# Layer with neighbourhood attention, bidirectional mLSTM, mixture of experts and embedding gate

A Trainium2 kernel in Tile, and a series of changes to it. Each change is traced through the code, then its result is given.

The first phase normalises and transposes the input in blocks of 512 tokens, projects it with split high and low operands, and writes queries, keys, values and gates to DRAM scratch tiles such as `q_s`, `qk_s`, `vm_s`, `so_s` and `kn_s`. Neighbourhood attention is a generator, `nas`, whose steps are pulled between projection steps and later between the backward state steps of the mLSTM. That backward loop stores the state of each of 16 chunks in `cb_s`, and a forward loop then mixes both directions, normalises, projects, and computes routing logits. Expert and final phases follow, with results gathered and scattered through DRAM. Tile orders accesses as the code writes them and hands out pool slots, while `manual_schedule` fixes the TensorE program order in the interleaved phases.

## The inputs

The reference program's inputs, by name, type and shape:

~~~text
x: float32 [1, 2048, 1024]
p: float32 [1, 1, 2048, 256]
w_in: float32 [1, 1024, 3600]
b_gate: float32 [1, 16]
conv_w: float32 [1, 5, 1024]
conv_b: float32 [1, 1024]
rpb: float32 [1, 8, 15, 31]
g_na: float32 [1, 512]
g_ml: float32 [1, 512]
w_out: float32 [1, 1024, 1024]
g_mix: float32 [1, 1024]
g_moe: float32 [1, 1024]
w_route_group: float32 [1, 1024, 4]
b_route_group: float32 [1, 4]
w_route_expert: float32 [1, 1024, 32]
b_route_expert: float32 [1, 32]
w_exp_gate: float32 [1, 32, 1024, 512]
w_exp_up: float32 [1, 32, 1024, 512]
w_exp_down: float32 [1, 32, 512, 1024]
g_ple: float32 [1, 1024]
w_ple: float32 [1, 256, 1024]
w_ple_gate: float32 [1, 1024, 1024]
g_final: float32 [1024]
~~~

## The kernel

This version passes the check below. Parts that the changes do not touch are left out, as marked.

~~~python
import math
from contextlib import ExitStack
import concourse.bass as bass
import concourse.tile as tile
from concourse import mybir
from concourse._compat import with_exitstack
F32 = mybir.dt.float32
R32 = mybir.dt.float32r
BF16 = mybir.dt.bfloat16
I32 = mybir.dt.int32
AF = mybir.ActivationFunctionType
OP = mybir.AluOpType
AX = mybir.AxisListType
PSUM = bass.MemoryType.PSUM
DRAM = bass.MemoryType.DRAM
S = 2048
D = 1024
EPS = 1e-6
NEG = -1e30
CONV = 5
def bcast_rows(ap, n, parts=128, off=0):
    return bass.AP(tensor=ap.tensor, offset=ap.offset + off, ap=[[0, parts], [1, n]])
# ... lines 23 to 29 left out
):
# ... lines 31 to 34 left out
    dpool = ctx.enter_context(tc.tile_pool(name="scratch", bufs=1, space=DRAM))
    cpool = ctx.enter_context(tc.tile_pool(name="consts", bufs=1))
    q_s = dpool.tile([8, 128, S], F32, name="q_s")
    kh_s = dpool.tile([8, 64, S], F32, name="kh_s")
    kl_s = dpool.tile([8, 64, S], F32, name="kl_s")
    v_s = dpool.tile([S, 512], F32, name="v_s")
    qk_s = dpool.tile([1024, S], F32, name="qk_s")
    vm_s = dpool.tile([S, 512], F32, name="vm_s")
    so_s = dpool.tile([S, 512], F32, name="so_s")
    N2, N3 = 10, 3
    NB = 32 + N2 + N3
    NOV = 26
    NT = NB + NOV
    y_s = dpool.tile([2 * S + NT * 128, D], F32, name="y_s")
    ji = cpool.tile([128, 128], I32, name="ji")
    nc.gpsimd.iota(ji, pattern=[[1, 128]], base=0, channel_multiplier=-1)
    ident = cpool.tile([128, 128], F32, name="ident")
    nc.vector.tensor_scalar(ident, ji, 0.0, None, op0=OP.is_equal)
    bg = cpool.tile([128, 16], F32, name="bg")
    nc.sync.dma_start(bg, bcast_rows(b_gate, 16))
    g_i = cpool.tile([128, 2, 4, 16], F32, name="g_i")
    g_f = cpool.tile([128, 2, 4, 16], F32, name="g_f")
    def tok(c):
        return slice(c * 128, c * 128 + 128)
    def rsqrt(pool, ss, n, w):
        v = pool.tile([128, w], F32, name="rs_v")
        nc.vector.tensor_scalar(v, ss, -0.5 / n, -0.5 * EPS, op0=OP.mult, op1=OP.add)
        ri = pool.tile([128, w], I32, name="rs_i")
        nc.vector.tensor_scalar(ri, v.bitcast(I32), 0x7fffffff, 1, op0=OP.bitwise_and, op1=OP.logical_shift_right)
        nc.vector.tensor_scalar(ri, ri, -1, 0x5f3759df - (1 << 22), op0=OP.mult, op1=OP.add)
        r = pool.tile([128, w], F32, name="rs_r")
        t = pool.tile([128, w], F32, name="rs_t")
# ... lines 67 to 76 left out
    def rms_scale(pool, src, n, sq):
        ss = pool.tile([128, 1], F32, name="ss")
        nc.scalar.activation(sq, src, AF.Square, accum_out=ss)
        return rsqrt(pool, ss, n, 1)
    def split(hi, lo, src, sc=1.0):
        nc.scalar.activation(hi, src, AF.Copy, scale=sc)
        if sc == 1.0:
            nc.vector.tensor_tensor(lo, src, hi.bitcast(F32), op=OP.subtract)
        else:
            nc.vector.scalar_tensor_tensor(lo, src, sc, hi.bitcast(F32), op0=OP.mult, op1=OP.subtract)
    def sb(stack, name, bufs, side=None):
        return stack.enter_context(tc.tile_pool(name=name, bufs=bufs, side=side, reuse_waits="tile"))
    def psb(stack, name, bufs, side=None):
        return stack.enter_context(tc.tile_pool(name=name, bufs=bufs, space=PSUM, side=side, reuse_waits="tile"))
    RW = 1088
    rp_s = dpool.tile([8, 128, RW], F32, name="rp_s")
    yn_s = dpool.tile([S, 512], F32, name="yn_s")
    nm_s = dpool.tile([128, 128], F32, name="nm_s")
    wi_s = dpool.tile([128, 128], F32, name="wi_s")
    kn_s = dpool.tile([S, 512], F32, name="kn_s")
    cb_s = dpool.tile([16, 128, 516], F32, name="cb_s")
    h_s = dpool.tile([S, D], F32, name="h_s")
    t_s = dpool.tile([S, D], F32, name="t_s")
    ple_s = dpool.tile([S, D], F32, name="ple_s")
    KC0 = (0, 8, 24, 32)
    CT = (0, 1, 1, 2)
    RB = ((0, 0, 12, 0), (8, 4, 16, -4), (16, 12, 16, -4), (24, 20, 12, -4))
    u_c = cpool.tile([128, 8, 16], F32, name="u_c")
    ws_c = cpool.tile([128, 8, 16], F32, name="ws_c")
    gd_c = cpool.tile([128, 8, 16], F32, name="gd_c")
    dcb = cpool.tile([128, 8, 16], F32, name="dcb")
    logit = cpool.tile([128, 16, 36], F32, name="logit")
    rev = cpool.tile([128, 128], F32, name="rev")
    ones = cpool.tile([128, 128], F32, name="ones")
    def gate_prep(gp, gps):
        j2 = gp.tile([128, 128], I32, name="j2", tag="g_b")
# ... lines 113 to 115 left out
        def T(nm, tag=None):
            return gp.tile([128, 128], F32, name=nm, tag=tag or nm)
        def P(shape):
            return gps.tile(shape, F32, name="gps", tag="mm")
        def local(src, nm):
            ps = P([128, 128])
            v = src.rearrange("p d h c -> p (d h c)")
            nc.tensor.matmul(ps[0:64], v[:, 0:64], ident, start=True, stop=True)
            nc.tensor.matmul(ps[64:128], v[:, 64:128], rev, start=True, stop=True)
            t = T(nm)
            nc.vector.tensor_copy(t, ps)
            return t
# ... lines 128 to 150 left out
        cm = gp.tile([128, 1], F32, name="g_cm")
# ... lines 152 to 158 left out
        row = gp.tile([1, 2, 8, 16], F32, name="g_row")
        nc.vector.tensor_copy(row.rearrange("p a b c -> p a (b c)"), pr)
        mrow = gp.tile([1, 8, 17], F32, name="g_mr")
# ... lines 162 to 164 left out
        mp_ = gp.tile([1, 8, 16], F32, name="g_mp")
# ... lines 166 to 170 left out
        mc = gp.tile([128, 1], F32, name="g_mc")
        nc.vector.tensor_copy(mc, pc)
        M = T("g_M", "g_e")
# ... lines 174 to 190 left out
        def turned(src):
            ps = P([128, 128])
            nc.tensor.transpose(ps, src, ident)
            t = gp.tile([128, 128], F32, name="g_t", bufs=2)
            nc.vector.tensor_copy(t, ps)
            return t
# ... lines 197 to 211 left out
    def na_phase(wk, psc):
        v_r = v_s.rearrange("(r c) d -> r c d", c=64)
        qhs, kls = [], []
        for i in range(2):
            qhs.append(wk.tile([128, 512], R32, name=f"qh{i}", bufs=1))
            kls.append(wk.tile([128, 1280], R32, name=f"kl{i}", bufs=1))
            nc.gpsimd.dma_start(qhs[i][64:128, :], na_hot[i])
        gna = wk.tile([128, 512], F32, name="gna", bufs=1)
# ... lines 220 to 223 left out
        def prep(u):
            pr, hg, h, j = units[u]
            K0 = 12 * pr
            if h % 8 == 0 and j == 0:
                for i in range(2):
                    nc.gpsimd.dma_start(kls[i][64:128, :], na_bad[pr])
            if h % 4 == 0 and j == 0:
                vL = []
                for rg in range(5):
                    r_ = K0 + 4 * rg
                    vL.append([])
                    for cb in range(4):
                        t = wk.tile([128, 256], F32, name="vL", tag="vL", bufs=22)
                        nc.sync.dma_start(t, v_r[r_:r_ + 4, KC0[cb]:KC0[cb] + 32, hg * 256:hg * 256 + 256])
                        vL[-1].append(t)
                cur["v"] = vL
                cur["o"] = {}
            if h % 4 == 0:
                cur["o"] = dict(cur["o"])
                cur["o"][j] = wk.tile([128, 4, 256], F32, name="o_all", bufs=3)
            if j == 0:
                kd = wk.tile([128, 1280], R32, name="kd")
                kl = kls[h % 2]
                ksl = slice(K0 * 64, K0 * 64 + 1280)
                kh = kh_s[h, :, ksl]
                nc.gpsimd.dma_start(kd, bass.AP(tensor=kh.tensor, offset=kh.offset,
                                                ap=[[0, 2], [S, 64], [1, 1280]]))
                nc.gpsimd.dma_start(kl[0:64, :], kl_s[h, :, ksl])
                bt = wk.tile([128, 528], F32, name="bt")
                nc.sync.dma_start(bt, bass.AP(tensor=rp_s.tensor, offset=rp_s.offset + h * 128 * RW + 255,
                                              ap=[[RW, 128], [1, 528]]))
                cur["k"] = kd, kl, bt
            r0 = RB[pr * 2 + j][0]
            qt = wk.tile([128, 512], R32, name="qt")
            nc.gpsimd.dma_start(qt, q_s[h, :, r0 * 64:r0 * 64 + 512])
            qh = qhs[j]
            nc.gpsimd.dma_start(qh[0:64, :], q_s[h, 0:64, r0 * 64:r0 * 64 + 512])
            mn = wk.tile([128, 4], F32, name="mn", bufs=3)
            sm = wk.tile([128, 4], F32, name="sm", bufs=3)
            return cur["k"] + (cur["v"], cur["o"][j], qt, qh, mn, sm)
        def score(u, cb, t):
            pr, hg, h, j = units[u]
            kd, kl, bt, vL, o_all, qt, qh, mn, sm = t
            r0, k0, nr, dk = RB[pr * 2 + j]
            n = nr * 32
            rl = k0 - 12 * pr
            kv = kd.rearrange("p (i c) -> p i c", c=64)
            lv = kl.rearrange("p (i c) -> p i c", c=64)
            sc = psc.tile([128, 512], F32, name="sc")
            qc = slice(cb * 128, cb * 128 + 128)
            kc = slice(KC0[cb], KC0[cb] + 32)
            nc.tensor.matmul(sc[:, :n], qt[:, qc], kv[:, rl:rl + nr, kc], start=True, stop=False)
            nc.tensor.matmul(sc[:, :n], qh[:, qc], lv[:, rl:rl + nr, kc], start=False, stop=True)
            pt = wk.tile([128, 512], F32, name="pt", tag="pt", bufs=3)
            b0 = (dk + 4) * 32 + 16 - 8 * CT[cb]
            nc.vector.tensor_tensor_reduce(pt[:, :n], sc[:, :n], bt[:, b0:b0 + n], -1.0, 3e38,
                                           op0=OP.add, op1=OP.min, accum_out=mn[:, cb:cb + 1])
            nc.scalar.activation(pt[:, :n], pt[:, :n], AF.Exp, bias=mn[:, cb:cb + 1], scale=-1.0,
                                 accum_out=sm[:, cb:cb + 1])
            return pt
        def turn_p(u, cb, pt):
            pr, hg, h, j = units[u]
            nch = RB[pr * 2 + j][2] // 4
            tp = psc.tile([128, 4, 128], F32, name="tp")
            for c in range(nch):
                nc.tensor.transpose(tp[:, c, :], pt[:, c * 128:(c + 1) * 128], ident)
            pT = wk.tile([128, 4, 128], F32, name="pT")
# ... lines 291 to 295 left out
        def weigh_v(u, cb, pT, t, po):
# ... lines 297 to 305 left out
            if cb == 3:
                rs = wk.tile([128, 4, 1], F32, name="rs")
                nc.vector.reciprocal(rs[:, :, 0], sm)
                nc.vector.tensor_tensor(o_all[:, :, hc:hc + 64], po, rs.to_broadcast([128, 4, 64]), op=OP.mult)
                if h % 4 == 3:
                    finish(o_all, r0, hg)
        def steps():
            T = {0: prep(0)}
            P, Q, O = {}, {}, {}
            n = len(units) * 4
            for i in range(n + 2):
                u, cb = divmod(i, 4)
                if i < n:
                    P[i] = score(u, cb, T[u])
                    if u + 1 < len(units) and cb == (3 if units[u + 1][0] > units[u][0] else 0):
                        T[u + 1] = prep(u + 1)
                yield
                if 1 <= i <= n:
                    u, cb = divmod(i - 1, 4)
                    Q[i - 1] = turn_p(u, cb, P.pop(i - 1))
                if 2 <= i:
                    u, cb = divmod(i - 2, 4)
                    if cb == 0:
                        O[u] = psc.tile([128, 4, 64], F32, name="po", bufs=1)
                    weigh_v(u, cb, Q.pop(i - 2), T[u], O[u])
                    if cb == 3:
                        del T[u], O[u]
        def finish(o_all, r0, hg):
            ss = wk.tile([128, 4, 4], F32, name="ss_o")
            for cp in range(2):
                sq = wk.tile([128, 8, 64], F32, name="sq_o", tag="pt", bufs=3)
# ... lines 337 to 350 left out
    FILL = 8 * 512
    def drain(g):
        for _ in g:
            pass
    def pull(g, n=1):
        for _ in range(n):
            if next(g, self_) is self_:
                return False
        return True
# ... lines 360 to 362 left out
    with ExitStack() as ph:
# ... lines 364 to 366 left out
        gml = epool.tile([128, 512], F32, name="gml", bufs=1)
        cw = epool.tile([128, CONV, 8], F32, name="cw", bufs=1)
        cb_ = epool.tile([128, 8], F32, name="cb_", bufs=1)
        tail = epool.tile([128, 8, 4], F32, name="tail", bufs=1)
        wpools = []
        def load_w(c0, w, sc=1.0):
            wpool = wpools[-1]
            pieces = []
            for k0 in range(0, 8, 2):
                raw = wpool.tile([128, 2, w], F32, name="w_raw", tag="w_raw", bufs=3)
                nc.sync.dma_start(raw, w_in[k0 * 128:(k0 + 2) * 128, c0:c0 + w].rearrange("(k p) c -> p k c", p=128))
                hi = wpool.tile([128, 2, w], R32, name="w_hi", tag="w_hi")
                lo = wpool.tile([128, 2, w], R32, name="w_lo", tag="w_lo")
# ... lines 380 to 383 left out
        def norm_block(xpool, ptp, b):
            hi = apool.tile([128, 8, 512], R32, name="a_hi", tag="a_hi")
            lo = apool.tile([128, 8, 512], R32, name="a_lo", tag="a_lo")
            aT[b] = (hi, lo)
            for t in range(4):
                r0 = b * 512 + t * 128
                xt = xpool.tile([128, D], F32, name="xt")
                nc.sync.dma_start(xt, x[r0:r0 + 128, :])
                xn = xpool.tile([128, D], F32, name="xn")
                r = rms_scale(xpool, xt, D, xn)
                nc.vector.scalar_tensor_tensor(xn, xt, r, gm, op0=OP.mult, op1=OP.mult)
                for k0 in (0, 4):
                    tp = ptp.tile([128, 4, 128], F32, name="tp")
                    for k in range(4):
                        nc.tensor.transpose(tp[:, k, :], xn[:, (k0 + k) * 128:(k0 + k + 1) * 128], ident)
                    split(hi[:, k0:k0 + 4, t * 128:(t + 1) * 128], lo[:, k0:k0 + 4, t * 128:(t + 1) * 128], tp)
        def group(ps, pairs):
            n = len(pairs)
            cols, c = 0, ps.shape[1]
            for i, (l_, r_) in enumerate(pairs):
                nc.tensor.matmul(ps, l_, r_, start=(i == 0), stop=(i == n - 1))
                cols += c
                if cols >= FILL and i < n - 1:
                    cols = 0
                    yield
        def col_group(W, ct, b):
            hi, lo = aT[b]
            ps = pmm.tile([128, 512], F32, name="mm")
            sl = slice(ct * 128, ct * 128 + 128)
            pairs = []
            for k in range(8):
                wh, wl = (w_[:, k % 2, sl] for w_ in W[k // 2])
                pairs += [(wh, hi[:, k, :]), (wh, lo[:, k, :]), (wl, hi[:, k, :])]
            yield from group(ps, pairs)
            return ps
        def row_group(W, w, b, t):
            hi, lo = aT[b]
            ps = pmm.tile([128, 512], F32, name="mm")
# ... lines 422 to 428 left out
        def do_qk(W, u, b, pool, is_k):
            for ct in range(2):
                h0 = u * 4 + ct * 2
                ps = yield from col_group(W, ct, b)
                eh = pool.tile([128, 512], R32, name="eh")
                el = pool.tile([128, 512], R32, name="el")
# ... lines 435 to 447 left out
        def do_v(W, u, b):
            for t in range(4):
                ps = yield from row_group(W, 256, b, t)
                ev = epool.tile([128, 512], F32, name="ev")
                nc.scalar.activation(ev[:, :256], ps[:, :256], AF.Copy)
                r0 = b * 512 + t * 128
                nc.scalar.dma_start(v_s[r0:r0 + 128, u * 256:u * 256 + 256], ev[:, :256])
                yield
        def do_vog(W, u, b):
            c0 = u * 260
            for t in range(4):
                ps = yield from row_group(W, 260, b, t)
                ev = epool.tile([128, 512], F32, name="ev")
                tt = b * 4 + t
                nv = max(0, min(512 - c0, 260))
                no = max(0, min(1024 - c0, 260)) - nv
                if nv:
                    nc.scalar.activation(ev[:, :nv], ps[:, :nv], AF.Copy)
                    nc.scalar.dma_start(vm_s[tok(tt), c0:c0 + nv], ev[:, :nv])
                if no:
                    oc = c0 + nv - 512
                    eo = ev[:, nv:nv + no]
                    nc.scalar.activation(eo, ps[:, nv:nv + no], AF.Tanh, scale=0.5)
                    nc.vector.scalar_tensor_tensor(eo, eo, 1.0, gml[:, oc:oc + no], op0=OP.add, op1=OP.mult)
                    nc.gpsimd.dma_start(so_s[tok(tt), oc:oc + no], eo)
                if u == 3:
                    gp = ps[:, 244:260].rearrange("p (d i h) -> p d i h", d=2, i=2)
# ... lines 475 to 479 left out
        held = []
        def natural_k(left=0):
            while len(held) > left:
                h, t0, n, acc = held.pop(0)
                for j0 in (0, 512):
                    m = min(n - j0, 512)
                    if m <= 0:
                        continue
                    full, rest = divmod(m, 128)
                    tp = pmm.tile([128, 4, 128], F32, name="mm")
                    kt = epool.tile([128, 4, 128], F32, name="ev")
                    for j in range(0, m, 128):
                        w = min(128, m - j)
                        nc.tensor.transpose(tp[0:w, j // 128, :], acc[:, j0 + j:j0 + j + w], ident)
                    hs = slice(h * 128, h * 128 + 128)
                    r0 = t0 + j0
                    if full:
                        nc.scalar.activation(kt[:, :full, :], tp[:, :full, :], AF.Copy)
                        nc.scalar.dma_start(kn_s[r0:r0 + full * 128, hs].rearrange("(j p) e -> p j e", p=128),
                                            kt[:, :full, :])
                    if rest:
                        nc.scalar.activation(kt[0:rest, full, :], tp[0:rest, full, :], AF.Copy)
                        nc.scalar.dma_start(kn_s[r0 + full * 128:r0 + m, hs], kt[0:rest, full, :])
        def do_mqk(W, u, b):
            for ct in range(2):
                c = u * 2 + ct
                z = epool.tile([128, 520], F32, name="z")
                o0 = 2 if b == 0 else 4
                if b == 0:
                    nc.vector.memset(z[:, 0:2], 0.0)
                else:
                    nc.vector.tensor_copy(z[:, 0:4], tail[:, c, :])
                if b == 3:
                    nc.vector.memset(z[:, 516:518], 0.0)
                ps = yield from col_group(W, ct, b)
                natural_k()
                nc.scalar.activation(z[:, o0:o0 + 512], ps, AF.Copy)
                if b < 3:
                    nc.vector.tensor_copy(tail[:, c, :], z[:, o0 + 508:o0 + 512])
                n = (510, 512, 512, 514)[b]
                t0 = 0 if b == 0 else b * 512 - 2
                acc = epool.tile([128, 520], F32, name="acc")
                nc.scalar.activation(acc[:, :n], z[:, 0:n], AF.Identity, bias=cb_[:, c:c + 1], scale=cw[:, 0, c:c + 1])
                for j in range(1, CONV):
                    nc.vector.scalar_tensor_tensor(acc[:, :n], z[:, j:j + n], cw[:, j, c:c + 1], acc[:, :n],
                                                   op0=OP.mult, op1=OP.add)
                nc.scalar.activation(z[:, :n], acc[:, :n], AF.Tanh)
                if c < 4:
                    nc.vector.tensor_scalar(z[:, :n], z[:, :n], 1.0, 128.0 ** -0.5, op0=OP.add, op1=OP.mult)
                    nc.vector.tensor_tensor(acc[:, :n], acc[:, :n], z[:, :n], op=OP.mult)
                else:
                    nc.vector.scalar_tensor_tensor(acc[:, :n], z[:, :n], 1.0, acc[:, :n], op0=OP.add, op1=OP.mult)
                nc.gpsimd.dma_start(qk_s[c * 128:c * 128 + 128, t0:t0 + n], acc[:, :n])
                if c >= 4:
                    held.append((c - 4, t0, n, acc))
                yield
        with ExitStack() as p0:
            wpools.append(sb(p0, "a_w0", 8))
            xpool = sb(p0, "a_x", 2)
            ptp = psb(p0, "a_tp", 2)
            gm = xpool.tile([128, D], F32, name="gm", bufs=1)
            nc.sync.dma_start(gm, bcast_rows(g_mix, D))
            def unit(kind, u):
                if kind == "q":
                    return load_w(u * 256, 256, 0.125), lambda W, b: do_qk(W, u, b, xpool, False)
                if kind == "k":
                    return load_w(512 + u * 256, 256), lambda W, b: do_qk(W, u, b, xpool, True)
                if kind == "v":
                    return load_w(1024 + u * 256, 256), lambda W, b: do_v(W, u, b)
                if kind == "g":
                    return load_w(2560 + u * 260, 260), lambda W, b: do_vog(W, u, b)
                return load_w(1536 + u * 256, 256), lambda W, b: do_mqk(W, u, b)
            def run(units, blocks):
                us = [unit(*u) for u in units]
                for b in blocks:
                    for W, f in us:
                        drain(f(W, b))
            def late(units, blocks):
                us = [unit(*units[0])]
                for i in range(len(units)):
                    if i + 1 < len(units):
                        us.append(unit(*units[i + 1]))
                    W, f = us[i]
                    for b in blocks:
                        yield from f(W, b)
            norm_block(xpool, ptp, 0)
            Wq = unit("q", 0)
            norm_block(xpool, ptp, 1)
            nc.sync.dma_start(gml, bcast_rows(g_ml, 512))
            for j in range(CONV):
                nc.sync.dma_start(cw[:, j, :], conv_w[0, j].rearrange("(c p) -> p c", p=128))
            nc.sync.dma_start(cb_, conv_b[0].rearrange("(c p) -> p c", p=128))
            for t_ in (gml, cw, cb_):
                nc.vector.tensor_scalar(t_, t_, 0.5, None, op0=OP.mult)
            rt = xpool.tile([8, 26, 32], F32, name="xt")
# ... lines 575 to 586 left out
            natural_k()
# ... lines 588 to 592 left out
        gw = sb(ph, "g_w", 1)
        wpools.append(sb(ph, "a_w1", 6))
        nas = na_phase(sb(na, "n_w", 2, "right"), psb(na, "n_sc", 2, "right"))
        with tc.manual_schedule(engines={mybir.EngineType.PE}):
            fill = late([("g", 3), ("g", 0), ("g", 1), ("g", 2)] + [("m", u) for u in (2, 3, 0, 1)], (2, 3))
            gate = gate_prep(gw, pmm)
            n = 0
            while pull(fill):
                pull(nas)
                if n >= 20:
                    pull(gate)
                n += 1
            drain(gate)
            natural_k()
    if stop <= 2:
        return
    with ExitStack() as ph:
        lc = sb(ph, "l_c", 1)
        lw = sb(ph, "l_w", 2)
        pqk = psb(ph, "l_qk", 1)
        pst = psb(ph, "l_st", 2)
        mk = []
        for d, op in ((0, OP.is_lt), (1, OP.is_gt)):
            m = lc.tile([128, 1, 128], F32, name=f"mk{d}")
            nc.vector.tensor_scalar(m[:, 0, :], ji, 0.0, NEG, op0=op, op1=OP.mult)
            mk.append(m.to_broadcast([128, 4, 128]))
        gmo = lc.tile([128, D], F32, name="gmo")
        nc.sync.dma_start(gmo, bcast_rows(g_moe, D))
        wr = lc.tile([128, 8, 36], F32, name="wr")
# ... lines 622 to 624 left out
        def load_vm(c):
            v1 = lw.tile([128, 4, 129], F32, name="v1")
            nc.sync.dma_start(v1[:, :, 0:128], vm_s[tok(c), :].rearrange("p (h e) -> p h e", h=4))
            nc.vector.memset(v1[:, :, 128:129], 1.0)
            return v1
        def weigh(d, cc, v1, act=False):
            vw = lw.tile([128, 4, 129], F32, name="vw")
            if act:
                for h in range(4):
                    nc.scalar.activation(vw[:, h, :], v1[:, h, :], AF.Copy, scale=ws_c[:, d * 4 + h, cc:cc + 1])
                return vw
            wv = ws_c[:, d * 4:d * 4 + 4, cc:cc + 1]
            nc.gpsimd.tensor_tensor(vw, v1, wv.to_broadcast([128, 4, 129]), op=OP.mult)
            return vw
        def new_state(d, cc, C, Cn, kn, vw, hps=(0, 1)):
            for hp in hps:
                st = pst.tile([128, 2, 129], F32, name="st")
                for j in range(2):
                    h = hp * 2 + j
                    nc.tensor.matmul(st[:, j, :], kn[:, h, :], vw[:, h, :], start=True, stop=True)
                for j in range(2):
                    h = hp * 2 + j
                    nc.vector.scalar_tensor_tensor(Cn[:, h, :], C[:, h, :], dcb[:, d * 4 + h, cc:cc + 1], st[:, j, :],
                                                   op0=OP.mult, op1=OP.add)
        def state():
            return lw.tile([128, 4, 129], F32, name="Cn", tag="C", bufs=3)
        def zero_state():
            C = state()
            nc.vector.memset(C, 0.0)
            return C
        def load_kn(c):
            kn = lw.tile([128, 4, 128], F32, name="kn")
            nc.sync.dma_start(kn, kn_s[tok(c), :].rearrange("p (h e) -> p h e", h=4))
            return kn
        def scores(c):
            qT = lw.tile([128, 4, 128], F32, name="qT")
            nc.sync.dma_start(qT, qv[:, 0:4, tok(c)])
            kT = lw.tile([128, 4, 128], F32, name="kT")
            nc.sync.dma_start(kT, qv[:, 4:8, tok(c)])
            qk = pqk.tile([128, 4, 128], F32, name="qk")
            for h in range(4):
                nc.tensor.matmul(qk[:, h, :], kT[:, h, :], qT[:, h, :], start=True, stop=True)
            out_ = []
            for d in range(2):
                cc = c if d == 0 else 15 - c
                bc = lw.tile([128, 4, 128], F32, name="bc")
                nc.sync.dma_start(bc, bass.AP(tensor=nm_s.tensor, offset=nm_s.offset + (d * 64 + cc) * 128,
                                              ap=[[0, 128], [2048, 4], [1, 128]]))
                qw = lw.tile([128, 4, 128], F32, name="qw", bufs=4)
                nc.sync.dma_start(qw, bass.AP(tensor=wi_s.tensor, offset=wi_s.offset + (d * 64 + cc) * 128,
                                              ap=[[0, 128], [2048, 4], [1, 128]]))
                nc.gpsimd.tensor_tensor(bc, bc, mk[d], op=OP.add)
                nc.gpsimd.tensor_tensor(qw, qw, qT, op=OP.mult)
                E = lw.tile([128, 4, 128], F32, name="E", bufs=4)
                for h in range(4):
                    nc.scalar.activation(E[:, h, :], bc[:, h, :], AF.Exp, bias=u_c[:, d * 4 + h, cc:cc + 1])
                nc.vector.tensor_tensor(E, qk, E, op=OP.mult)
                out_.append((E, qw))
            return out_
        def sides(c):
            v1 = load_vm(c)
            Cb = lw.tile([128, 4, 129], F32, name="Cb")
            nc.sync.dma_start(Cb, cb_s[c].rearrange("p (h e) -> p h e", h=4))
            kn = load_kn(c)
            so = lw.tile([128, 4, 128], F32, name="so")
            nc.sync.dma_start(so, so_s[tok(c), :].rearrange("p (h e) -> p h e", h=4))
            return v1, Cb, kn, so
        with tc.manual_schedule(engines={mybir.EngineType.PE}):
            s0, s1, s2, s3 = {}, {}, {}, {}
            C = zero_state()
            ld = {c: (load_kn(c), load_vm(c)) for c in (15, 14)}
            for c in range(15, -1, -1):
                nc.gpsimd.dma_start(cb_s[c], C.rearrange("p h e -> p (h e)"))
                if c > 1:
                    ld[c - 2] = load_kn(c - 2), load_vm(c - 2)
                if c:
                    kn, v1 = ld.pop(c)
                    vw = weigh(1, 15 - c, v1, True)
                    pull(nas)
                    Cn = state()
                    new_state(1, 15 - c, C, Cn, kn, vw, (0,))
                    pull(nas)
                    new_state(1, 15 - c, C, Cn, kn, vw, (1,))
                    C = Cn
                if c == 2:
                    E0 = scores(0)
            s0[0] = E0, sides(0)
            drain(nas)
        na.close()
        wopool = sb(wo, "wo", 2, "right")
        his, los = [], []
        for k in range(8):
            raw = lw.tile([128, D], F32, name="wo_raw", bufs=3)
            nc.sync.dma_start(raw, w_out[0, k * 128:(k + 1) * 128, :])
            hi = wopool.tile([128, D], R32, name="wo_hi", bufs=8)
            lo = wopool.tile([128, D], R32, name="wo_lo", bufs=8)
            split(hi, lo, raw)
            his.append(hi)
            los.append(lo)
        pnd = psb(ph, "l_nd", 2)
        pmm = psb(ph, "l_mm", 3)
        def mix(c, d, hf, Eq, v1, Cd):
            cc = c if d == 0 else 15 - c
            E, qw = Eq
            dn = lw.tile([128, 4], F32, name="dn")
            for hp_ in range(2):
                nd = pnd.tile([128, 2, 129], F32, name="nd", tag="nd")
# ... lines 732 to 748 left out
        def head_norm(hf, so):
            ss = lw.tile([128, 4], F32, name="ss_m")
            sq = lw.tile([128, 128], F32, name="sq_m", bufs=1)
            for h in range(4):
                nc.scalar.activation(sq, hf[:, h, :], AF.Square, accum_out=ss[:, h:h + 1])
            r = rsqrt(lw, ss, 128, 4)
            for h in range(4):
                nc.vector.scalar_tensor_tensor(hf[:, h, :], hf[:, h, :], r[:, h:h + 1], so[:, h, :],
                                               op0=OP.mult, op1=OP.mult)
        def turn(c, hf):
            yn = lw.tile([128, 512], F32, name="yn")
            nc.sync.dma_start(yn, yn_s[tok(c), :])
            yh = lw.tile([128, 8, 128], R32, name="yh")
            yl = lw.tile([128, 8, 128], R32, name="yl")
            for k0 in (0, 4):
                ty = pmm.tile([128, 4, 128], F32, name="mm")
# ... lines 765 to 769 left out
        def project(c2, yh, yl, hx):
            ps = pmm.tile([128, 512], F32, name="mm")
            cs = slice(c2 * 512, c2 * 512 + 512)
            m = 0
            for k in range(8):
                for a_, w_ in ((yh, his[k]), (yh, los[k]), (yl, his[k])):
                    nc.tensor.matmul(ps, a_[:, k, :], w_[:, cs], start=(m == 0), stop=(m == 23))
                    m += 1
            nc.vector.tensor_tensor(hx[:, cs], ps, hx[:, cs], op=OP.add)
        def norm_t(c, hx):
            nc.gpsimd.dma_start(h_s[tok(c), :], hx)
            tn = lw.tile([128, D], F32, name="tn")
            r = rms_scale(lw, hx, D, tn)
            nc.vector.scalar_tensor_tensor(tn, hx, r, gmo, op0=OP.mult, op1=OP.mult)
            nc.gpsimd.dma_start(t_s[tok(c), :], tn)
            return tn
        def turn_t(tn):
            tT = lw.tile([128, 8, 128], F32, name="tT", bufs=1)
            for k0 in (0, 4):
                tp = pmm.tile([128, 4, 128], F32, name="mm")
                for k in range(4):
                    nc.tensor.transpose(tp[:, k, :], tn[:, (k0 + k) * 128:(k0 + k + 1) * 128], ident)
                nc.scalar.activation(tT[:, k0:k0 + 4, :], tp, AF.Copy)
            return tT
        def route(c, tT):
            lg = pmm.tile([128, 36], F32, name="mm")
            for k in range(8):
                nc.tensor.matmul(lg, tT[:, k, :], wr[:, k, :], start=(k == 0), stop=(k == 7))
            nc.vector.tensor_copy(logit[:, c, :], lg)
        C = zero_state()
        with tc.manual_schedule(engines={mybir.EngineType.PE}):
            for i in range(1, 20):
                c1, c2, c3, c4 = i - 1, i - 2, i - 3, i - 4
                if 0 <= c1 < 16:
                    Eqs, (v1, Cb, kn, so) = s0.pop(c1)
                    hf = lw.tile([128, 4, 128], F32, name="hf")
                    if c1 < 15:
                        vw = weigh(0, c1, v1)
                        Cn = state()
                        new_state(0, c1, C, Cn, kn, vw, (0,))
                    mix(c1, 0, hf, Eqs[0], v1, C)
                    if c1 < 15:
                        new_state(0, c1, C, Cn, kn, vw, (1,))
                        C = Cn
                    mix(c1, 1, hf, Eqs[1], v1, Cb)
                    head_norm(hf, so)
                    s1[c1] = hf
                if 0 <= c2 < 16:
                    s2[c2] = turn(c2, s1.pop(c2))
                if 0 <= c3 < 16:
                    yh, yl = s2.pop(c3)
                    hx = lw.tile([128, D], F32, name="hx")
                    nc.sync.dma_start(hx, x[tok(c3), :])
                    project(0, yh, yl, hx)
                if 0 <= c4 < 16:
                    tT = turn_t(s3.pop(c4))
                if i < 16:
                    s0[i] = scores(i), sides(i)
# ... lines 828 to 835 left out
    w1 = cpool.tile([128, 16], F32, name="w1")
    w2 = cpool.tile([128, 16], F32, name="w2")
    idx = cpool.tile([128, NT], I32, name="idx")
    dst = cpool.tile([128, NT], I32, name="dst")
    eid = cpool.tile([1, 32], I32, name="eid")
    oid = cpool.tile([1, NOV], I32, name="oid")
    novr = cpool.tile([1, 1], I32, name="novr")
    with ExitStack() as ph:
# ... lines 844 to 847 left out
        def rt3(nm, n=32):
            return rp.tile([128, 16, n], F32, name=nm)
        def b3(ap, n):
            return ap.rearrange("p (c o) -> p c o", o=1).to_broadcast([128, 16, n])
        def be(ap, n=32):
            return ap.rearrange("p (o e) -> p o e", o=1).to_broadcast([128, 16, n])
        def tt(o, a, b_, op):
            nc.vector.tensor_tensor(o, a, b_, op=op)
        br = rp.tile([128, 36], F32, name="br")
        nc.sync.dma_start(br[:, 0:4], bcast_rows(b_route_group, 4))
        nc.sync.dma_start(br[:, 4:36], bcast_rows(b_route_expert, 32))
        io = rp.tile([128, 128], F32, name="io")
        nc.gpsimd.iota(io, pattern=[[1, 128]], base=0, channel_multiplier=0, allow_small_or_imprecise_dtypes=True)
        vcol = rp.tile([128, 32], F32, name="vcol")
        nc.gpsimd.iota(vcol, pattern=[[128, 32]], base=1, channel_multiplier=1, allow_small_or_imprecise_dtypes=True)
        dump = rp.tile([128, NT], F32, name="dump")
        nc.gpsimd.iota(dump, pattern=[[128, NT]], base=2 * S + 1, channel_multiplier=1,
                       allow_small_or_imprecise_dtypes=True)
        tri = rp.tile([128, 128], BF16, name="tri")
        nc.vector.tensor_scalar(tri, ji, 0.0, None, op0=OP.is_gt)
        oneb = rp.tile([128, 128], BF16, name="oneb")
# ... lines 869 to 873 left out
        def red(nm, src, op):
            o = rp.tile([128, 16], F32, name=nm)
            nc.vector.tensor_reduce(o, src, axis=AX.X, op=op)
            return o
        def first_max(nm, src, n):
            m = red(nm + "m", src, OP.max)
            eq = rt3(nm + "e", n)
            tt(eq, src, b3(m, n), OP.is_lt)
            nc.vector.scalar_tensor_tensor(eq, eq, 1000.0, be(io[:, 0:n], n), op0=OP.mult, op1=OP.add)
            ix = red(nm + "i", eq, OP.min)
            tt(eq, be(io[:, 0:n], n), b3(ix, n), OP.is_equal)
            return m, eq
# ... lines 886 to 897 left out
        oh = rp.tile([128, 16, 32], BF16, name="oh")
# ... lines 899 to 913 left out
        px = rps.tile([128, 16, 32], F32, name="px")
        nc.tensor.matmul(px.rearrange("p c e -> p (c e)"), tri, ohv, start=True, stop=True)
        tb = rps.tile([128, 16, 32], F32, name="tb")
        nc.tensor.matmul(tb.rearrange("p c e -> p (c e)"), oneb, ohv, start=True, stop=True)
        pre = rp.tile([128, 17, 32], F32, name="pre")
# ... lines 919 to 924 left out
        def r1(nm):
            return rp.tile([128, 32], F32, name=nm)
        key = r1("key")
        nc.vector.scalar_tensor_tensor(key, cnt, 32.0, io[:, 0:32], op0=OP.mult, op1=OP.subtract)
        cmpm = rp.tile([128, 32, 32], F32, name="cmpm")
# ... lines 930 to 947 left out
        ovi = rp.tile([128, 32], I32, name="ovi")
# ... lines 949 to 964 left out
        ecol = rp.tile([32, 2], F32, name="ecol")
# ... lines 966 to 968 left out
        def by_rank(col, row, op, hi_, o_):
            pc = rps.tile([32, 32], F32, name="pc")
            nc.tensor.matmul(pc[:, 0:1], row[0:1, :], ones[0:1, 0:1], start=True, stop=True)
            rc = rp.tile([32, 1], F32, name="rc", bufs=2)
            nc.vector.tensor_copy(rc, pc[:, 0:1])
            em = rp.tile([32, 32], F32, name="em", bufs=2)
            nc.vector.tensor_scalar(em, io[0:32, 0:32], rc, None, op0=op)
            pe_ = rps.tile([32, 32], F32, name="pc")
# ... lines 977 to 981 left out
        pix = rps.tile([128, NT], F32, name="pix")
        n = 0
        iom = io[:, 0:NT]
        for kk, o_ in enumerate((oh1, oh2)):
            tt(o_, o_, sl, OP.mult)
            sf = red(f"sf{kk}", o_, OP.add)
            bi = rp.tile([128, 16], I32, name=f"bi{kk}")
            nc.vector.tensor_copy(bi, sf)
            nc.vector.tensor_scalar(bi, bi, 7, None, op0=OP.arith_shift_right)
            bf = rp.tile([128, 16], F32, name=f"bf{kk}")
            nc.vector.tensor_copy(bf, bi)
            of = rp.tile([128, 16], F32, name=f"of{kk}")
            nc.vector.scalar_tensor_tensor(of, bf, -128.0, sf, op0=OP.mult, op1=OP.add)
            for c in range(16):
                oo = rp.tile([128, 128], F32, name="oo", bufs=3)
                nc.gpsimd.tensor_scalar(oo, io, of[:, c:c + 1], None, op0=OP.is_equal)
                ob = rp.tile([128, NT], F32, name="ob", bufs=3)
# ... lines 999 to 1002 left out
        ixs = rp.tile([128, NT], F32, name="ixs")
# ... lines 1004 to 1009 left out
        wpr = pp.tile([128, 2, D], F32, name="wpr", bufs=1)
        nc.sync.dma_start(wpr, w_ple[0].rearrange("(k p) c -> p k c", p=128))
        wph = pp.tile([128, 2, D], R32, name="wph", bufs=1)
        wpl = pp.tile([128, 2, D], R32, name="wpl", bufs=1)
        split(wph, wpl, wpr)
        for c in range(16):
            pt = pp.tile([128, 256], F32, name="pt_p")
            nc.sync.dma_start(pt, p[0, 0, tok(c), :])
            tp = pps.tile([128, 2, 128], F32, name="ptp")
            for k in range(2):
                nc.tensor.transpose(tp[:, k, :], pt[:, k * 128:k * 128 + 128], ident)
            th = pp.tile([128, 2, 128], R32, name="pth")
            tl = pp.tile([128, 2, 128], R32, name="ptl")
            split(th, tl, tp)
            po = pp.tile([128, D], F32, name="po_p")
            for c2 in range(2):
                ps = pps.tile([128, 512], F32, name="pmm")
# ... lines 1027 to 1036 left out
    with ExitStack() as ph:
        NPC = 14
        wp = ph.enter_context(tc.tile_pool(name="m_w", reuse_waits="tile", bufs=NPC))
        pgu = ph.enter_context(tc.tile_pool(name="m_gu", reuse_waits="tile", bufs=4, space=PSUM))
        ptr = ph.enter_context(tc.tile_pool(name="m_tr", reuse_waits="tile", bufs=2, space=PSUM))
        py = ph.enter_context(tc.tile_pool(name="m_y", reuse_waits="tile", bufs=2, space=PSUM))
        def piece(src):
            raw = wp.tile([128, D], F32, name="m_raw", tag="m_raw", bufs=4)
            nc.sync.dma_start(raw.rearrange("p (k c) -> p k c", k=src.shape[1]), src)
            hi = wp.tile([128, D], R32, name="m_hi", tag="m_hi")
            lo = wp.tile([128, D], R32, name="m_lo", tag="m_lo")
            split(hi, lo, raw)
            return hi, lo
        def expert(ev):
            out_ = []
            for w_, rows in ((w_exp_gate, 256), (w_exp_up, 256), (w_exp_down, 128)):
                out_.append([piece(w_[0, bass.ds(ev, 1), k * rows:(k + 1) * rows, :]
                                   .rearrange("o (k p) f -> p (o k) f", p=128)) for k in range(4)])
            return out_
        def transposed(pool, src, n, nm, bufs):
            hi = pool.tile([128, n, 128], R32, name=nm + "h", bufs=bufs)
            lo = pool.tile([128, n, 128], R32, name=nm + "l", bufs=bufs)
            for k0 in range(0, n, 4):
                tp = ptr.tile([128, 4, 128], F32, name="tr")
                for k in range(4):
                    nc.tensor.transpose(tp[:, k, :], src[:, (k0 + k) * 128:(k0 + k + 1) * 128], ident)
                split(hi[:, k0:k0 + 4, :], lo[:, k0:k0 + 4, :], tp)
            return hi, lo
# ... lines 1065 to 1075 left out
        with tc.tile_pool(name="m_x", reuse_waits="tile", bufs=2) as mp:
            scat = []
            def blocks(weights, ixs_, dsts, again=False):
                xs = []
                for ix in ixs_:
                    xg = mp.tile([128, D], F32, name="xg", bufs=3)
# ... lines 1082 to 1084 left out
                gps_ = [(pgu.tile([128, 512], F32, name="gu"), xh, xl) for xh, xl in xs]
                prod(gps_, weights[0], 512, 0)
                hss = []
                for ps, _, _ in gps_:
                    hs = mp.tile([128, 512], F32, name="hs", bufs=3)
                    nc.scalar.activation(hs, ps, AF.Silu)
                    hss.append(hs)
                ups_ = [(pgu.tile([128, 512], F32, name="gu"), xh, xl) for xh, xl in xs]
                prod(ups_, weights[1], 512, 0)
                for hs, (ps, _, _), ds_ in zip(hss, ups_, dsts):
                    nc.vector.tensor_tensor(hs, ps, hs, op=OP.mult)
                    hh, hl = transposed(mp, hs, 4, "h", 2)
                    yo = mp.tile([128, D], F32, name="yo")
                    for c2 in range(2):
                        ps_y = py.tile([128, 512], F32, name="py")
# ... lines 1100 to 1108 left out
            with tc.For_i(0, nov) as j:
                oe = mp.tile([1, 1], I32, name="oe")
                nc.vector.tensor_copy(oe, oid[0:1, bass.ds(j, 1)])
                ov_ = nc.sync.value_load(oe[0:1, 0:1], min_val=0, max_val=31)
                ox = mp.tile([128, 1], I32, name="ox")
                nc.vector.tensor_copy(ox, idx[:, bass.ds(j + NB, 1)])
                od = mp.tile([128, 1], I32, name="od")
# ... lines 1116 to 1131 left out
        ep = ph.enter_context(tc.tile_pool(name="e_x", reuse_waits="tile", bufs=2))
        gpl = ep.tile([128, D], F32, name="gpl", bufs=1)
        nc.sync.dma_start(gpl, bcast_rows(g_ple, D))
        gfi = ep.tile([128, D], F32, name="gfi", bufs=1)
        nc.sync.dma_start(gfi, bcast_rows(g_final, D))
        wg = [piece(w_ple_gate[0, k * 128:k * 128 + 128, :].rearrange("(k p) f -> p k f", p=128)) for k in range(8)]
        def ple_in(c):
            h = ep.tile([128, D], F32, name="h2", bufs=3)
            nc.sync.dma_start(h, h_s[tok(c), :])
            pl = ep.tile([128, D], F32, name="pl")
            nc.sync.dma_start(pl, ple_s[tok(c), :])
            for r0, w_ in ((0, w1), (S, w2)):
                yg = ep.tile([128, D], F32, name="yg")
                nc.sync.dma_start(yg, y_s[r0 + c * 128:r0 + c * 128 + 128, :])
                nc.vector.scalar_tensor_tensor(h, yg, w_[:, c:c + 1], h, op0=OP.mult, op1=OP.add)
            n_ = ep.tile([128, D], F32, name="n2")
# ... lines 1148 to 1150 left out
        def ple_out(c, h, pl, nh, nl):
            n_ = ep.tile([128, D], F32, name="n3")
            for c2 in range(2):
                ps = pgu.tile([128, 512], F32, name="gu")
# ... lines 1155 to 1168 left out
_INS = ['x', 'p', 'w_in', 'b_gate', 'conv_w', 'conv_b', 'rpb', 'g_na', 'g_ml', 'w_out', 'g_mix', 'g_moe',
# ... lines 1170 to 1190 left out
def host_arrays(inputs):
    import numpy as np
    arrays = {n: np.ascontiguousarray(inputs[n]) for n in _INS}
    arrays['na_hot'], arrays['na_bad'] = _na_consts()
    return arrays
def kernel(**inputs):
# ... lines 1197 to 1200 left out
    for name, a in host_arrays(inputs).items():
        arrays[f"in_{name}_dram"] = a
        args.append(nc.dram_tensor(f"in_{name}_dram", a.shape, mybir.dt.from_np(a.dtype), kind="ExternalInput").ap())
    args.append(nc.dram_tensor("out_0_dram", (1, S, D), F32, kind="ExternalOutput").ap())
# ... lines 1205 to 1209 left out
~~~

## The check

Each version is built for the chip and then run in the instruction-level simulator with its race detector on. The run must end, and the outputs must be finite and agree with the reference within bounds. A version can fail by a data race (a PSUM bank conflict among them), a semaphore race, a deadlock, NaN or inf, wrong values, a read of memory that it has not written, or a refusal by the build. The simulator fills memory that was never written with NaN and refuses most reads of bytes that still belong to an earlier tile. Tile gives a tile its slot at its first write; tiles of one tag take their slots in the order in which the code first writes them, while other ready work may be reordered; a deadlock over slots is found when the kernel is built.

## Change 1, to the kernel above

~~~diff
--- before.py
+++ after.py
@@ -467,8 +467,10 @@
                 if no:
                     oc = c0 + nv - 512
                     eo = ev[:, nv:nv + no]
-                    nc.scalar.activation(eo, ps[:, nv:nv + no], AF.Tanh, scale=0.5)
-                    nc.vector.scalar_tensor_tensor(eo, eo, 1.0, gml[:, oc:oc + no], op0=OP.add, op1=OP.mult)
+                    nc.scalar.activation(eo, ps[:, nv:nv + no], AF.Exp, scale=-1.0)
+                    nc.vector.tensor_scalar(eo, eo, 1.0, None, op0=OP.add)
+                    nc.vector.reciprocal(eo, eo)
+                    nc.gpsimd.tensor_tensor(eo, eo, gml[:, oc:oc + no], op=OP.mult)
                     nc.gpsimd.dma_start(so_s[tok(tt), oc:oc + no], eo)
                 if u == 3:
                     gp = ps[:, 244:260].rearrange("p (d i h) -> p d i h", d=2, i=2)
~~~

The output gate is now built as `Exp` of the negated input, plus one, reciprocal, then a GpSimd product with `gml`, instead of `Tanh`, plus one, times `gml`. Two things are to be checked: whether `eo` stays finite and ordered through its four steps on three engines, and whether the factor held in `gml` is the one that the new gate expression needs.

`eo` is `ev[:, nv:nv + no]`, one SBUF slice that `Exp` on ScalarE fills from `ps` and three steps read and write back: `tensor_scalar` and `reciprocal` on VectorE, `tensor_tensor` on GpSimd, then the store to `so_s`. The tracked dependencies on those bytes make each step wait for the one above it. The Trainium skill ("PSUM — Partial Sum Buffer") says that GpSimd cannot touch PSUM, and its operands `eo` and `gml` are both in SBUF. If `Exp` does not reach inf, the reciprocal is finite too. The chain is ordered and likely finite.

After `reciprocal`, `eo` holds 1 / (1 + exp(-x)), which is sigmoid(x), the whole gate. The loop `for t_ in (gml, cw, cb_):` still multiplies `gml` by 0.5. That half belonged to tanh(x/2) + 1, which equals 2 sigmoid(x). The product is now 0.5 sigmoid(x) times `g_ml`.

`head_norm` computes `r` from `hf` before `so` enters and then multiplies by `r` and `so`, so the half is not normalised away. The mLSTM share of what the output projection receives has half its value.

Verdict: it gives wrong values.

Result: the version gave wrong values.

~~~text
output 0 (1, 2048, 1024): relative error 7.485e-01 (under 2e-2 is asked for); farthest at (0, 700, 854): -14.148512840270996 for 33.38981246948242
~~~

## Change 2, to the kernel above

~~~diff
--- before.py
+++ after.py
@@ -512,7 +512,6 @@
                 if b == 3:
                     nc.vector.memset(z[:, 516:518], 0.0)
                 ps = yield from col_group(W, ct, b)
-                natural_k()
                 nc.scalar.activation(z[:, o0:o0 + 512], ps, AF.Copy)
                 if b < 3:
                     nc.vector.tensor_copy(tail[:, c, :], z[:, o0 + 508:o0 + 512])
@@ -530,8 +529,6 @@
                 else:
                     nc.vector.scalar_tensor_tensor(acc[:, :n], z[:, :n], 1.0, acc[:, :n], op0=OP.add, op1=OP.mult)
                 nc.gpsimd.dma_start(qk_s[c * 128:c * 128 + 128, t0:t0 + n], acc[:, :n])
-                if c >= 4:
-                    held.append((c - 4, t0, n, acc))
                 yield
         with ExitStack() as p0:
             wpools.append(sb(p0, "a_w0", 8))
@@ -584,7 +581,6 @@
                       ("m", 0), ("m", 1)):
                 run([u], (0, 1))
             run([("m", 2), ("m", 3)], (0, 1))
-            natural_k()
             norm_block(xpool, ptp, 2)
             norm_block(xpool, ptp, 3)
             run([("q", 0), ("q", 1)], (2, 3))
@@ -603,7 +599,6 @@
                     pull(gate)
                 n += 1
             drain(gate)
-            natural_k()
     if stop <= 2:
         return
     with ExitStack() as ph:
@@ -652,9 +647,17 @@
             C = state()
             nc.vector.memset(C, 0.0)
             return C
-        def load_kn(c):
+        def back_load(c):
+            kT = lw.tile([128, 4, 128], F32, name="kT")
+            nc.sync.dma_start(kT, qv[:, 4:8, tok(c)])
+            return kT, load_vm(c)
+        def back_turn(c, kT):
+            ps = pqk.tile([128, 4, 128], F32, name="qk")
+            for h in range(4):
+                nc.tensor.transpose(ps[:, h, :], kT[:, h, :], ident)
             kn = lw.tile([128, 4, 128], F32, name="kn")
-            nc.sync.dma_start(kn, kn_s[tok(c), :].rearrange("p (h e) -> p h e", h=4))
+            nc.scalar.activation(kn, ps, AF.Copy)
+            nc.scalar.dma_start(kn_s[tok(c), :], kn.rearrange("p h e -> p (h e)"))
             return kn
         def scores(c):
             qT = lw.tile([128, 4, 128], F32, name="qT")
@@ -685,27 +688,27 @@
             v1 = load_vm(c)
             Cb = lw.tile([128, 4, 129], F32, name="Cb")
             nc.sync.dma_start(Cb, cb_s[c].rearrange("p (h e) -> p h e", h=4))
-            kn = load_kn(c)
+            kn = lw.tile([128, 4, 128], F32, name="kn")
+            nc.sync.dma_start(kn, kn_s[tok(c), :].rearrange("p (h e) -> p h e", h=4))
             so = lw.tile([128, 4, 128], F32, name="so")
             nc.sync.dma_start(so, so_s[tok(c), :].rearrange("p (h e) -> p h e", h=4))
             return v1, Cb, kn, so
         with tc.manual_schedule(engines={mybir.EngineType.PE}):
             s0, s1, s2, s3 = {}, {}, {}, {}
             C = zero_state()
-            ld = {c: (load_kn(c), load_vm(c)) for c in (15, 14)}
+            ld = {15: back_load(15)}
+            kn = back_turn(15, ld[15][0])
             for c in range(15, -1, -1):
+                pull(nas)
                 nc.gpsimd.dma_start(cb_s[c], C.rearrange("p h e -> p (h e)"))
-                if c > 1:
-                    ld[c - 2] = load_kn(c - 2), load_vm(c - 2)
                 if c:
-                    kn, v1 = ld.pop(c)
-                    vw = weigh(1, 15 - c, v1, True)
+                    ld[c - 1] = back_load(c - 1)
+                    vw = weigh(1, 15 - c, ld[c][1], True)
+                    kn2 = back_turn(c - 1, ld[c - 1][0])
                     pull(nas)
                     Cn = state()
-                    new_state(1, 15 - c, C, Cn, kn, vw, (0,))
-                    pull(nas)
-                    new_state(1, 15 - c, C, Cn, kn, vw, (1,))
-                    C = Cn
+                    new_state(1, 15 - c, C, Cn, kn, vw)
+                    C, kn = Cn, kn2
                 if c == 2:
                     E0 = scores(0)
             s0[0] = E0, sides(0)
~~~

Natural-layout keys are no longer made in `do_mqk`; the backward state loop now transposes `kT` in `back_turn` and stores `kn_s` there. Two things are to be checked: whether every `kn_s` block is stored before `sides` loads it, and whether the slots of `kT`, `kn`, `v1` and `qk` are released in an order that the fixed TensorE program order can satisfy.

`back_turn(15, ...)` runs before the loop, and `back_turn(c - 1, ...)` runs for `c` from 15 to 1, so all 16 blocks of `kn_s` are stored, block 0 when `c` is 1. `sides(0)` stands after the loop and `sides(i)` in the forward loop, so each load follows its store in code order and waits for it. `scores` contracts `kT` over its partitions, so these are head channels, and each transpose gives token rows, the layout that "p (h e)" flattens.

`lw` gives `kT`, `kn` and `v1` two slots each, and `pqk` gives `qk` one. In the backward loop a new `kT`, `kn` or `v1` takes the slot of the tile two back. That `kT` has been transposed and that `v1` weighed in earlier code. For chunk `c - 1`, `kn` replaces chunk `c + 1`, whose `new_state` matmuls belong to the trip before and precede these transposes on TensorE.

The copy into `kn` therefore runs and empties `qk`. `scores(0)` frees `qk` with two VectorE products. `sides(0)` takes a `kn` slot, at the latest chunk 1's after `new_state` at `c` equal to 1. No wait points forward.

Verdict: it passes the check.

Result: the version passed the check.

## Change 3, to the kernel above

~~~diff
--- before.py
+++ after.py
@@ -317,7 +317,7 @@
                 u, cb = divmod(i, 4)
                 if i < n:
                     P[i] = score(u, cb, T[u])
-                    if u + 1 < len(units) and cb == (3 if units[u + 1][0] > units[u][0] else 0):
+                    if cb == 0 and u + 1 < len(units):
                         T[u + 1] = prep(u + 1)
                 yield
                 if 1 <= i <= n:
@@ -594,7 +594,7 @@
         wpools.append(sb(ph, "a_w1", 6))
         nas = na_phase(sb(na, "n_w", 2, "right"), psb(na, "n_sc", 2, "right"))
         with tc.manual_schedule(engines={mybir.EngineType.PE}):
-            fill = late([("g", 3), ("g", 0), ("g", 1), ("g", 2)] + [("m", u) for u in (2, 3, 0, 1)], (2, 3))
+            fill = late([("g", 3), ("g", 0), ("g", 1), ("g", 2)] + [("m", u) for u in range(4)], (2, 3))
             gate = gate_prep(gw, pmm)
             n = 0
             while pull(fill):
~~~

Each next unit is now prepared after column block 0 in every case, and the late `m` units run in ascending order. Two things are to be checked: whether `kls[i][64:128, :]` still holds the current unit's `na_bad` rows for all four of its `score` calls, and whether every `held` entry reaches `kn_s` under the new unit order.

`prep` loads both `kls[i][64:128, :]` from `na_bad[pr]` when `h % 8 == 0 and j == 0`, at the unit that opens a `pr`, and each `kls` tile has `bufs=1`. With `cb == 0`, the `prep` that opens `pr` 1 stands after `score(u, 0, ...)` of the last unit of `pr` 0, and before its `score` calls for `cb` 1, 2 and 3. Those three read `lv` over all 128 partitions, so code order gives them `na_bad[1]`.

The two tables cannot agree. That last unit has `j` 1 and query rows 8 to 15, at buffer rows 8 to 15 with `K0` 0. For `pr` 1 and `j` 1, query rows 24 to 31 lie at buffer rows 12 to 19 with `K0` 12, while `na_hot[j]` stays the same. The term added to these scores belongs to queries four buffer rows higher in number.

In the late order, key tiles `c` 4 to 7 come last. The next column group pops each earlier entry of `held`, and `natural_k()` after `drain(gate)` pops the final one, so `kn_s` is complete. The attention of three column blocks is wrong.

Verdict: it gives wrong values.

Result: the version gave wrong values.

~~~text
output 0 (1, 2048, 1024): relative error 2.383e-01 (under 2e-2 is asked for); farthest at (0, 703, 884): -18.50227165222168 for 21.32233238220215
~~~

## Change 4, on top of change 2

~~~diff
--- before.py
+++ after.py
@@ -477,29 +477,6 @@
                         nc.vector.tensor_tensor(g_i[:, d, :, cc], gp[:, d, 0, :], bv[:, d, 0, :], op=OP.add)
                         nc.vector.tensor_tensor(g_f[:, d, :, cc], gp[:, d, 1, :], bv[:, d, 1, :], op=OP.add)
                 yield
-        held = []
-        def natural_k(left=0):
-            while len(held) > left:
-                h, t0, n, acc = held.pop(0)
-                for j0 in (0, 512):
-                    m = min(n - j0, 512)
-                    if m <= 0:
-                        continue
-                    full, rest = divmod(m, 128)
-                    tp = pmm.tile([128, 4, 128], F32, name="mm")
-                    kt = epool.tile([128, 4, 128], F32, name="ev")
-                    for j in range(0, m, 128):
-                        w = min(128, m - j)
-                        nc.tensor.transpose(tp[0:w, j // 128, :], acc[:, j0 + j:j0 + j + w], ident)
-                    hs = slice(h * 128, h * 128 + 128)
-                    r0 = t0 + j0
-                    if full:
-                        nc.scalar.activation(kt[:, :full, :], tp[:, :full, :], AF.Copy)
-                        nc.scalar.dma_start(kn_s[r0:r0 + full * 128, hs].rearrange("(j p) e -> p j e", p=128),
-                                            kt[:, :full, :])
-                    if rest:
-                        nc.scalar.activation(kt[0:rest, full, :], tp[0:rest, full, :], AF.Copy)
-                        nc.scalar.dma_start(kn_s[r0 + full * 128:r0 + m, hs], kt[0:rest, full, :])
         def do_mqk(W, u, b):
             for ct in range(2):
                 c = u * 2 + ct
@@ -683,8 +660,6 @@
                     nc.scalar.activation(E[:, h, :], bc[:, h, :], AF.Exp, bias=u_c[:, d * 4 + h, cc:cc + 1])
                 nc.vector.tensor_tensor(E, qk, E, op=OP.mult)
                 out_.append((E, qw))
-            return out_
-        def sides(c):
             v1 = load_vm(c)
             Cb = lw.tile([128, 4, 129], F32, name="Cb")
             nc.sync.dma_start(Cb, cb_s[c].rearrange("p (h e) -> p h e", h=4))
@@ -692,7 +667,7 @@
             nc.sync.dma_start(kn, kn_s[tok(c), :].rearrange("p (h e) -> p h e", h=4))
             so = lw.tile([128, 4, 128], F32, name="so")
             nc.sync.dma_start(so, so_s[tok(c), :].rearrange("p (h e) -> p h e", h=4))
-            return v1, Cb, kn, so
+            return out_, v1, Cb, kn, so
         with tc.manual_schedule(engines={mybir.EngineType.PE}):
             s0, s1, s2, s3 = {}, {}, {}, {}
             C = zero_state()
@@ -710,8 +685,7 @@
                     new_state(1, 15 - c, C, Cn, kn, vw)
                     C, kn = Cn, kn2
                 if c == 2:
-                    E0 = scores(0)
-            s0[0] = E0, sides(0)
+                    s0[0] = scores(0)
             drain(nas)
         na.close()
         wopool = sb(wo, "wo", 2, "right")
@@ -804,7 +778,7 @@
             for i in range(1, 20):
                 c1, c2, c3, c4 = i - 1, i - 2, i - 3, i - 4
                 if 0 <= c1 < 16:
-                    Eqs, (v1, Cb, kn, so) = s0.pop(c1)
+                    Eqs, v1, Cb, kn, so = s0.pop(c1)
                     hf = lw.tile([128, 4, 128], F32, name="hf")
                     if c1 < 15:
                         vw = weigh(0, c1, v1)
@@ -827,7 +801,7 @@
                 if 0 <= c4 < 16:
                     tT = turn_t(s3.pop(c4))
                 if i < 16:
-                    s0[i] = scores(i), sides(i)
+                    s0[i] = scores(i)
                 if 0 <= c3 < 16:
                     project(1, yh, yl, hx)
                     s3[c3] = norm_t(c3, hx)
~~~

The unused `natural_k` and `held` are deleted, and the body of `sides` is merged into `scores`, so chunk 0's side loads are issued where `scores(0)` is called. Two things are to be checked: whether `v1` and `kn` slots suffice with chunk 0's side tiles live during the remaining backward steps, and whether `cb_s[0]` and `kn_s[tok(0)]` are written before their loads.

`v1` and `kn` have two slots each in `lw`. At `c` equal to 2, `scores(0)` takes the slots of chunk 2, whose `weigh` and `new_state` precede it in the code. At `c` equal to 1, chunk 0's `v1` waits for `weigh` of chunk 1, and its `kn` for the `new_state` matmuls of chunk 1. Neither of those reads a chunk 0 tile. TensorE reaches the matmuls after four transposes that need chunk 0's `kT` and the `qk` slot, which the products in `scores(0)` free. The slots suffice.

`cb_s[c]` is stored by `nc.gpsimd.dma_start(cb_s[c], ...)` at the head of each trip. When `scores(0)` is called at `c` equal to 2, the code has stored blocks 15 to 2. Block 0 is stored two trips later. Dependencies follow code order, so the load of `cb_s[0]` into `Cb` has no earlier write to wait for, and it reads memory that nothing has written.

`kn_s[tok(0), :]` is a second fault: `back_turn(0)` stores it one trip later. Its load stands below the `Cb` load in the code and must wait for chunk 2's `new_state` to free a `kn` slot, while both `Cb` slots are free, so `cb_s` is met first. The simulator's fill there is NaN.

Verdict: it produces NaN or inf.

Result: the version produced NaN or inf.

~~~text
NonfiniteError: cb_s_81 has 66048 nan elements, 100%
~~~

## Change 5, to the kernel above

~~~diff
--- before.py
+++ after.py
@@ -569,8 +569,6 @@
             for j in range(CONV):
                 nc.sync.dma_start(cw[:, j, :], conv_w[0, j].rearrange("(c p) -> p c", p=128))
             nc.sync.dma_start(cb_, conv_b[0].rearrange("(c p) -> p c", p=128))
-            for t_ in (gml, cw, cb_):
-                nc.vector.tensor_scalar(t_, t_, 0.5, None, op0=OP.mult)
             rt = xpool.tile([8, 26, 32], F32, name="xt")
             nc.vector.memset(rt, 0.0)
             nc.sync.dma_start(rt[:, 5:20, 0:31], rpb[0])
@@ -584,7 +582,6 @@
                       ("m", 0), ("m", 1)):
                 run([u], (0, 1))
             run([("m", 2), ("m", 3)], (0, 1))
-            natural_k()
             norm_block(xpool, ptp, 2)
             norm_block(xpool, ptp, 3)
             run([("q", 0), ("q", 1)], (2, 3))
~~~

The loop that multiplies `gml`, `cw` and `cb_` by 0.5 is removed, as is the `natural_k()` call after the first `m` units. Two things are to be checked: whether the entry left in `held` keeps its `acc` slot until a later `natural_k` stores it, and whether the `Tanh` forms in `do_vog` and `do_mqk` receive operands at the scale they assume.

`run([("m", 2), ("m", 3)], (0, 1))` ends with one entry in `held`: head 3, `t0` 510, `n` 512, since each earlier entry was popped by the `natural_k()` of the following column group. The next `natural_k()` is inside the next `do_mqk`, such as that of `("m", 2)` in `late`, above the line where that call first writes its own `acc`. The entry's tile is from `epool`, which `late` still uses after `p0` has closed. Its rows 510 to 1021 reach `kn_s` ahead of `load_kn` in the code, so this place holds.

In `do_mqk`, `acc` is the convolution plus bias, a, and `z` is its `Tanh`. With halved `cw` and `cb_`, `acc` times (1 + `z`) is (a/2)(1 + tanh(a/2)), which is a sigmoid(a). Without the halves it is a(1 + tanh a): for a = 1, 1.76 in place of 0.73. Queries and keys in `qk_s` are wrong.

In `do_vog`, tanh(x/2) + 1 is 2 sigmoid(x), and `gml` now supplies no half, so `so` is doubled. `head_norm` multiplies by `so` after computing `r`, which leaves the doubling in the output.

Verdict: it gives wrong values.

Result: the version gave wrong values.

~~~text
output 0 (1, 2048, 1024): relative error 7.821e-01 (under 2e-2 is asked for); farthest at (0, 794, 135): -15.787251472473145 for 29.785343170166016
~~~

## Change 6, to the kernel above

~~~diff
--- before.py
+++ after.py
@@ -530,8 +530,6 @@
                 else:
                     nc.vector.scalar_tensor_tensor(acc[:, :n], z[:, :n], 1.0, acc[:, :n], op0=OP.add, op1=OP.mult)
                 nc.gpsimd.dma_start(qk_s[c * 128:c * 128 + 128, t0:t0 + n], acc[:, :n])
-                if c >= 4:
-                    held.append((c - 4, t0, n, acc))
                 yield
         with ExitStack() as p0:
             wpools.append(sb(p0, "a_w0", 8))
~~~

The lines in `do_mqk` that append key tiles with `c >= 4` to `held` are removed, while the `natural_k()` calls and the store to `qk_s` stay. Two things are to be checked: whether every block of `kn_s` is written before `load_kn` reads it, and whether the `natural_k()` calls remain valid with the contents that `held` then has.

The two stores into `kn_s` stand in `natural_k`, inside `while len(held) > left:`. `held` starts as `[]`, and its entries came from `held.append((c - 4, t0, n, acc))`, the removed line. At each call the test is 0 > 0, so neither store is ever issued. `acc` still goes to `qk_s`, which is a different DRAM tile.

The first reader is `load_kn(15)` in `ld = {c: (load_kn(c), load_vm(c)) for c in (15, 14)}`. It loads `kn_s[tok(15), :]`, 128 rows of 512 floats, and not one of them has been written. With no earlier write on those bytes, no dependency holds the load back, and the load meant for `kn`, the stationary operand of `new_state`, reads the NaN fill. On a chip, whatever that DRAM held before would serve as keys.

The `natural_k()` calls remain legal. The function and the list both exist, an empty list skips the loop body, so `held.pop(0)` is not reached and no `mm` or `ev` tile is asked for. The calls do nothing, and the keys that `load_kn` reads for the backward state are not numbers.

Verdict: it produces NaN or inf.

Result: the version produced NaN or inf.

~~~text
NonfiniteError: kn_s_80 has 65536 nan elements, 100%
~~~

## Change 7, to the kernel above

~~~diff
--- before.py
+++ after.py
@@ -594,7 +594,7 @@
         wpools.append(sb(ph, "a_w1", 6))
         nas = na_phase(sb(na, "n_w", 2, "right"), psb(na, "n_sc", 2, "right"))
         with tc.manual_schedule(engines={mybir.EngineType.PE}):
-            fill = late([("g", 3), ("g", 0), ("g", 1), ("g", 2)] + [("m", u) for u in (2, 3, 0, 1)], (2, 3))
+            fill = late([("g", 3), ("g", 0), ("g", 1), ("g", 2)] + [("m", u) for u in range(4)], (2, 3))
             gate = gate_prep(gw, pmm)
             n = 0
             while pull(fill):
~~~

The late `m` units for blocks 2 and 3 now run in the order 0, 1, 2, 3 instead of 2, 3, 0, 1. Two things are to be checked: whether the last `acc` in `held` keeps its slot and reaches `kn_s` before `load_kn` reads it, and whether `tail[:, c, :]` carries the right columns into each block whatever the unit order.

Key tiles have `c` 4 to 7, from units 2 and 3, which now end the list. Blocks 2 and 3 append eight entries to `held`. Seven are popped by `natural_k()` in the following column group, above the line where that group writes its own `acc`. The eighth is head 3, `t0` 1534, `n` 514. `while pull(fill)` then ends, so no further `do_mqk` asks for an `acc` slot, and `natural_k()` after `drain(gate)` pops this entry.

Its first pass has `m` 512 and stores rows 1534 to 2045. Its second has `m` 2, so `full` 0 and `rest` 2, and stores rows 2046 and 2047. `load_kn(15)` stands in the next phase and depends on these stores to `kn_s`, so it waits for them.

`tail[:, c, :]` has its own four columns for each `c`. For `b` 1 or 2, `o0` is 4 and `z[:, 512:516]` saves the block's last four tokens; the next block of the same `c` copies them to `z[:, 0:4]`. `late` runs block 2 before block 3 inside each unit, so no value crosses units and their order leaves every window intact.

Verdict: it passes the check.

Result: the version passed the check.
